# A change to a kernel

A Trainium2 kernel in Tile for eight cores. Each change is traced through the code before it is run; then its result is given, and at the end why.

## The inputs

From the reference program:

~~~python
D_MODEL = 1024
BATCH = 1
SEQ = 256
DEPTH = 2
N_MEM = 256
BLOCK_Q = 128
EPS = 1e-6
ROPE_THETA = 10000.0
DA_HEADS = 4
DA_DIM = 64
DA_QK = DA_HEADS * 2 * DA_DIM
DA_V = DA_HEADS * 2 * DA_DIM
SB_HEADS = 4
SB_DIM = 128
SB_W = SB_HEADS * SB_DIM
GD_HEADS = 4
GD_DIM = 128
GD_W = GD_HEADS * GD_DIM
GD_CONV = 4
GD_CHUNK = 64
N_BRANCH = 3
IN_SPLITS = (DA_QK, DA_QK, DA_V, SB_W, SB_W, SB_W, GD_W, GD_W, GD_W, GD_W, GD_HEADS, GD_HEADS, N_BRANCH * D_MODEL)
D_IN = 2 * DA_QK + DA_V + 3 * SB_W + 4 * GD_W + 2 * GD_HEADS + N_BRANCH * D_MODEL
X_HEADS = 4
X_DIM = 128
X_W = X_HEADS * X_DIM
D_FF_DENSE = 2816
N_EXPERTS = 8
TOP_K = 2
D_FF_EXPERT = 3584
N_DENSE_LAYERS = (DEPTH + 1) // 2
N_MOE_LAYERS = DEPTH // 2
kernel_name = 'hybrid_diff_stickbreak_deltanet_moe'
~~~

The reference program's inputs, by name, type and shape, before any split over the cores:

~~~text
x: bfloat16 [1, 256, 1024]
mem: bfloat16 [1, 256, 1024]
norm_mix: bfloat16 [2, 1024]
w_in: bfloat16 [2, 1024, 8200]
gd_conv: bfloat16 [2, 4, 1536]
lam_q1: bfloat16 [2, 64]
lam_k1: bfloat16 [2, 64]
lam_q2: bfloat16 [2, 64]
lam_k2: bfloat16 [2, 64]
da_subln: bfloat16 [2, 128]
gd_a_log: bfloat16 [2, 4]
gd_dt_bias: bfloat16 [2, 4]
gd_norm: bfloat16 [2, 128]
w_br_a: bfloat16 [2, 512, 1024]
w_br_b: bfloat16 [2, 512, 1024]
w_br_c: bfloat16 [2, 512, 1024]
w_out: bfloat16 [2, 1024, 1024]
norm_x: bfloat16 [2, 1024]
norm_mem: bfloat16 [2, 1024]
w_q_x: bfloat16 [2, 1024, 512]
w_kv_x: bfloat16 [2, 1024, 1024]
w_o_x: bfloat16 [2, 512, 1024]
norm_ffn: bfloat16 [2, 1024]
w_gate_dense: bfloat16 [1, 1024, 2816]
w_up_dense: bfloat16 [1, 1024, 2816]
w_down_dense: bfloat16 [1, 2816, 1024]
w_router: bfloat16 [1, 1024, 8]
w_gate_exp: bfloat16 [1, 8, 1024, 3584]
w_up_exp: bfloat16 [1, 8, 1024, 3584]
w_down_exp: bfloat16 [1, 8, 3584, 1024]
norm_final: bfloat16 [1024]
~~~

## The kernel

This version passes the check below. Parts that the changes do not touch are left out, as marked.

~~~python
import math
import numpy as np
import ml_dtypes
import concourse.bass as bass
import concourse.tile as tile
from concourse import mybir
BF = mybir.dt.bfloat16
F16 = mybir.dt.float16
F32 = mybir.dt.float32
I32 = mybir.dt.int32
A = mybir.AluOpType
AF = mybir.ActivationFunctionType
AX = mybir.AxisListType
ALL = ("core_a", "core_b", "hbm")
GRP = [list(range(8))]
EPS = 1e-6
NEG = -1.0e30
RS128 = 128.0 ** -0.5
def input_shard_spec():
    return {
        "w_br_a": (None, None, ALL),
        "w_br_b": (None, None, ALL),
# ... lines 23 to 36 left out
def _tables():
# ... lines 38 to 46 left out
        same = (i[:, None] // (2 * s)) == (i[None, :] // (2 * s))
# ... lines 48 to 63 left out
    C = np.zeros((128, 256), np.float32)
    S = np.zeros((128, 256), np.float32)
    for p in range(128):
        C[p] = c[:, p % 32]
        S[p] = -s[:, p % 32] if (p % 64) < 32 else s[:, p % 32]
    t["rope"] = np.concatenate([C, S], axis=1)
    t["ropeh"] = np.stack([np.concatenate([C[:, h * 128:h * 128 + 128], S[:, h * 128:h * 128 + 128]], 1) for h in range(2)]).reshape(256, 256)
    t["iota"] = np.tile(np.arange(256, dtype=np.float32)[None], (128, 1))
    t["eye8"] = np.eye(8, dtype=np.float32)
    return t
def kernel(tc, ins, outs):
    nc = tc.nc
    out = outs[0]
    pid = nc.partition_id()
# ... lines 78 to 82 left out
    def table(name, dt):
        key = (name, dt)
        if key not in tb:
            arr = tabs[name]
            if dt == BF:
                arr = arr.astype(ml_dtypes.bfloat16)
            elif dt == F16:
                arr = arr.astype(np.float16)
            tb[key] = nc.inline_tensor(np.ascontiguousarray(arr), name=f"tab_{name}_{dt.name if hasattr(dt, 'name') else dt}".replace(".", "_"))
        return tb[key]
    from contextlib import ExitStack
    es = ExitStack()
    with es:
        reg = es.enter_context(tc.sbuf_pool(name="reg", bufs=1))
        pp = es.enter_context(tc.psum_pool(name="ps", bufs=4))
        flip = [0]
        def PS(shape, dt=F32, tag=None):
            if tag is None:
                flip[0] ^= 1
                tag = "go"[flip[0]]
            return pp.tile(shape, dt, tag="ps" + tag, name="ps" + tag)
        def PG(shape, dt=F32):
            return PS(shape, dt, "g")
        def PO(shape, dt=F32):
            return PS(shape, dt, "o")
        KB = 1024
        SLOT = 24 * KB
        BYTES = {BF: 2, F16: 2, F32: 4, I32: 4}
        def R(shape, dt, name, off):
            return reg.tile(shape, dt, name=name, offset=off)
        class Area:
            def __init__(self, base, limit):
                self.base, self.cur, self.limit, self.memo = base, base, limit, {}
            def __call__(self, shape, dt, name, tag=None):
                tag = tag or name
                n = BYTES[dt]
# ... lines 119 to 128 left out
        LOW = 7 * SLOT
        TOP = LOW + 39 * KB + 768
        CT = Area(LOW, LOW + 11 * KB)
        MA = Area(LOW + 11 * KB, TOP)
        MIX = Area(5 * SLOT, 7 * SLOT)
        FFA = Area(5 * SLOT, 7 * SLOT)
        agC = MA([128, 8, 296], BF, "agC0", "agC")
        MB = Area(LOW + 11 * KB + 4736, TOP)
        AG = {"agA", "agB", "agC", "agD"}
        class _W:
            cur = MIX
        area = _W()
        def W(shape, dt, name, tag=None):
            if tag in AG and area.cur is not MB or tag == "agC":
                return MA(shape, dt, name, tag)
            return area.cur(shape, dt, name, tag)
        mm = nc.tensor.matmul
        act = nc.scalar.activation
        V = nc.vector
        G = nc.gpsimd
        nc.scalar.preload_act_table_set("natural_log_exp_and_others")
        def after(ins, prev):
            tc.add_manual_dep(ins.ins, prev.ins.name, mybir.DependencyInfo(mybir.DependencyClass.Sync, mybir.DependencyReason.DATA), reason="pace")
        pace = []
        def bulk(out, in_, depth=3):
            d = nc.sync.dma_start(out=out, in_=in_)
            if len(pace) >= depth:
                after(d, pace[-depth])
            pace.append(d)
        identb = CT([128, 128], BF, "identb")
        identh = CT([128, 128], F16, "identh")
        identf = CT([128, 128], F32, "identf")
        U = CT([128, 128], F32, "U")
# ... lines 162 to 167 left out
        onesb = CT([128, 128], BF, "onesb")
        onesf = CT([128, 256], F32, "onesf")
        onehot = CT([128, 8], F32, "onehot")
        epsc = CT([128, 1], F32, "epsc")
        onec = CT([128, 1], F32, "onec")
        cb = MA([128, 4, 128], BF, "cb")
# ... lines 174 to 177 left out
        gtc = CT([128, 24], F32, "gtc")
# ... lines 179 to 184 left out
        nexpA = MA([128, 2], F32, "nexpA")
        sgn = MA([128, 2, 2], F32, "sgn")
        dtv = MA([128, 2, 2, 2], F32, "dtv")
        gfin = CT([128, 1024], BF, "gfin")
        wr = CT([128, 8], BF, "wr")
        wrf = CT([128, 8], F32, "wrf")
        MA.memo["diag"] = (MA.cur, 3 * KB)
        XA = Area(MA.cur, MA.cur + 3 * KB)
        MA.cur += 3 * KB
        xin = R([128, 2, 1024], BF, "xin", 3 * SLOT)
        memin = R([128, 2, 1024], BF, "memin", 3 * SLOT + 4 * KB)
        memg = [R([128, 8, 256], F16, "memg%d" % l, 3 * SLOT + 8 * KB + l * 4 * KB) for l in range(2)]
        xg0 = R([128, 8, 256], F16, "xg0", 3 * SLOT + 16 * KB)
        xown = R([128, 2, 128], BF, "xown", 3 * SLOT + 20 * KB)
        S = nc.sync
        S.dma_start(out=rows[0:8, :], in_=ins["norm_mix"][0].rearrange("(a p) -> a p", p=128))
        for b in range(2):
            S.dma_start(out=xin[:, b, :], in_=ins["x"][0, b * 128:(b + 1) * 128, :])
        S.dma_start(out=cb[:], in_=table("cb", BF)[:, :].rearrange("p (a q) -> p a q", a=4))
        for s3 in (1, 0, 2):
            S.dma_start(out=rowc[s3 * 4:s3 * 4 + 4, :], in_=ins["gd_conv"][0, :, bass.ds(s3 * 512 + g * 128, 128)])
# ... lines 206 to 208 left out
        G.dma_start(out=rowb[0:16, :], in_=ins["norm_mem"][:, :].rearrange("l (a p) -> (l a) p", p=128))
        G.dma_start(out=rowb[16:18, :], in_=ins["da_subln"][:, :])
        G.dma_start(out=rowb[18:20, :], in_=ins["gd_norm"][:, :])
        G.dma_start(out=rowb[20:21, :], in_=ins["norm_mix"][1:2, bass.ds(pid * 128, 128)])
        G.dma_start(out=rowb[21:23, :], in_=ins["norm_x"][:, :])
        G.dma_start(out=rowb[23:25, :], in_=ins["norm_ffn"][:, :])
        V.tensor_copy(identb[:], cb[:, 0, :])
        mtri = cb[:, 2, :]
        V.tensor_copy(identh[:], cb[:, 0, :])
        V.tensor_copy(identf[:], cb[:, 0, :])
        V.tensor_copy(U[:], cb[:, 1, :])
        V.tensor_copy(lneg[:], cb[:, 3, :])
        win = ins["w_in"]
        lw = {}
        def load_layer_win(l, base):
            d = {}
            DM = (lambda out, in_: bulk(out, in_, 2)) if l else (lambda out, in_: nc.sync.dma_start(out=out, in_=in_))
            wgd = R([128, 4, 8, 128], BF, f"wgd{l}", base)
            wab = R([128, 8, 8], BF, f"wab{l}", base + 8 * KB)
            wv = R([128, 8, 2, 128], BF, f"wv{l}", base + 8 * KB + 128)
            wsb = R([128, 2, 8, 128], BF, f"wsb{l}", base + 12 * KB + 128)
            wda = R([128, 2, 8, 128], BF, f"wda{l}", base + 16 * KB + 128)
            wga = R([128, 3, 8, 128], BF, f"wga{l}", base + 20 * KB + 128)
            wdsw = R([128, 2, 8, 128], BF, f"wdsw{l}", base + 26 * KB + 128)
            def ld(dst, off):
                DM(out=dst, in_=win[l, :, bass.ds(off, 128)].rearrange("(k p) n -> p k n", p=128))
            for i, o in enumerate((3584, 3072)):
                ld(wgd[:, i], o + g * 128)
            if l == 0:
                nc.sync.dma_start(out=lvl[:], in_=table("lvl", F16)[:, :, :])
            DM(out=wab[:], in_=win[l, :, 5120:5128].rearrange("(k p) n -> p k n", p=128))
            ld(wgd[:, 2], 4096 + g * 128)
            ld(wsb[:, 0], 1536 + g * 128)
            ld(wsb[:, 1], 2048 + g * 128)
            if l == 0:
                nc.sync.dma_start(out=msb[:], in_=table("msb", BF)[hs, :].rearrange("p (b q) -> p b q", b=2))
            ld(wv[:, :, 0, :], 2560 + g * 128)
            ld(wv[:, :, 1, :], 1024 + g * 128)
            if l == 0:
                nc.sync.dma_start(out=rope[:], in_=table("rope", F32)[:, :])
                nc.sync.dma_start(out=mda[:], in_=table("mda", BF)[hs, :])
                for i, nme in enumerate(("lam_q1", "lam_k1", "lam_q2", "lam_k2")):
                    nc.sync.dma_start(out=lamv[:, i], in_=ins[nme][:, :].rearrange("l d -> (l d)").unsqueeze(0).to_broadcast([128, 128]).rearrange("p (l d) -> p l d", l=2))
            ld(wda[:, 0], 0 + g * 128)
            ld(wda[:, 1], 512 + g * 128)
            ld(wgd[:, 3], 4608 + g * 128)
            d.update(wgd=wgd, wab=wab, wv=wv, wsb=wsb, wda=wda, wga=wga, wdsw=wdsw, ldg=lambda: [ld(wga[:, i], 5128 + i * 1024 + pid * 128) for i in range(3)])
            return d
        def load_layer_small(l, base):
            d = {}
            DM = (lambda out, in_: bulk(out, in_, 2)) if l else (lambda out, in_: nc.sync.dma_start(out=out, in_=in_))
# ... lines 260 to 270 left out
        def load_wkv(l):
            wkv = R([128, 2, 8, 128], BF, f"wkv{l}", 4 * SLOT + 4 * KB + l * 4 * KB)
            for i in range(2):
                nc.sync.dma_start(out=wkv[:, i], in_=ins["w_kv_x"][l, :, bass.ds(i * 512 + g * 128, 128)].rearrange("(k p) n -> p k n", p=128))
            return wkv
        lw[0] = load_layer_win(0, 0)
        V.memset(onesb[:], 1.0)
        V.memset(onesf[:], 1.0)
        V.memset(epsc[:], EPS)
        V.memset(onec[:], 1.0)
# ... lines 281 to 285 left out
        S.dma_start(out=xown[:], in_=ins["x"][0, :, bass.ds(pid * 128, 128)].rearrange("(b p) d -> p b d", p=128))
        nc.sync.dma_start(out=memin[:], in_=ins["mem"][0].rearrange("(b p) d -> p b d", p=128))
        wkvs = [load_wkv(0), load_wkv(1)]
        FC = [(0, 128), (128, 128), (256, 96)]
# ... lines 290 to 294 left out
        for i, (o, n) in enumerate(FC):
            nc.sync.dma_start(out=wfd[0:n, i, :], in_=ins["w_down_dense"][0, o:o + n, :])
        S.dma_start(out=onehot[:], in_=table("eye8", F32)[bass.ds(pid, 1), :].to_broadcast([128, 8]))
        S.dma_start(out=iota[:], in_=table("iota", F32)[:, :])
        S.dma_start(out=gfin[:], in_=ins["norm_final"][:].unsqueeze(0).to_broadcast([128, 1024]))
        S.dma_start(out=wr[:], in_=ins["w_router"][0])
        for l in (1,):
            for s3 in range(3):
                S.dma_start(out=rowc[l * 12 + s3 * 4:l * 12 + s3 * 4 + 4, :], in_=ins["gd_conv"][l, :, bass.ds(s3 * 512 + g * 128, 128)])
        def moe_load(i):
            sl = [4, 3, 2, 0, 5, 6, 1][i]
            a = R([128, 8, 512], BF, f"mg{i}", sl * SLOT)
            b = R([128, 8, 512], BF, f"mu{i}", sl * SLOT + 8 * KB)
            c = R([128, 4, 1024], BF, f"md{i}", sl * SLOT + 16 * KB)
            for q in range(4):
                bulk(a[:, q * 2:q * 2 + 2], ins["w_gate_exp"][0, 0, q * 256:(q + 1) * 256, i * 512:(i + 1) * 512].rearrange("(k p) n -> p k n", p=128))
            for q in range(4):
                bulk(b[:, q * 2:q * 2 + 2], ins["w_up_exp"][0, 0, q * 256:(q + 1) * 256, i * 512:(i + 1) * 512].rearrange("(k p) n -> p k n", p=128))
            for q in range(4):
                bulk(c[:, q], ins["w_down_exp"][0, 0, i * 512 + q * 128:i * 512 + (q + 1) * 128, :])
            mg_.append(a), mu_.append(b), md_.append(c)
        mg_, mu_, md_ = [], [], []
        psg = PG([128, 8], BF)
        nc.tensor.transpose(psg[:], rows[:], identb[0:8, 0:8])
        V.tensor_copy(gt[:, 0:8], psg[:])
        def gains_conv(l):
            ps = PO([128, 24], BF)
            if l == 0:
                nc.tensor.transpose(ps[:, 0:12], rowc[0:12, :], identb[0:12, 0:12])
            else:
                nc.tensor.transpose(ps[:, 0:24], rowc[0:24, :], identb[0:24, 0:24])
            V.tensor_copy(gtc[:, l * 12:l * 12 + 12], ps[:, l * 12:l * 12 + 12])
        def gains_b():
            ps = PO([128, 25], BF)
            nc.tensor.transpose(ps[:], rowb[:], identb[0:25, 0:25])
            V.tensor_copy(gt[:, 8:33], ps[:])
        def gcol(i):
            return gt[:, i:i + 1]
        def rsqrt_act(dst, src, scale):
            act(dst, src, AF.Ln, bias=epsc[:], scale=scale)
            act(dst, dst, AF.Exp, scale=-0.5)
        def sigmoid_act(dst, yc, n=128):
            act(dst, yc, AF.Exp, scale=-1.0)
            act(dst, dst, AF.Ln, bias=onec[0:n])
            act(dst, dst, AF.Exp, scale=-1.0)
        def bcast_rstd(rtok, dst):
            ps = PS([128, 2, 128])
            for b in range(2):
                dg = W([128, 128], F32, "dg", "dg%d" % b)
                V.tensor_scalar(dg[:], identf[:], rtok[:, b:b + 1], None, op0=A.mult)
                mm(ps[:, b, :], onesf[:, 0:128], dg[:], start=True, stop=True)
            V.tensor_copy(dst[:], ps[:].rearrange("p b q -> p (b q)"))
        cnt = [0]
        def exchange(dst, src, pat, kind):
            with tc.collective(replica_groups=GRP, shared_outs=[dst], sems=1) as cc:
                (rs,) = cc.sems
                inc = cc.remote_dma_broadcast_einops(dst, src, remote_sem=rs, **{kind: pat})
                cc.wait_inc(rs, inc, acquire=[dst])
        def dt_prep():
            act(nexpA[:], alog[:, 0, :], AF.Exp)
            V.tensor_scalar(nexpA[:], nexpA[:], -1.0, None, op0=A.mult)
            for l in range(2):
                V.tensor_copy(dtv[:, l, :, 0], alog[:, 1, l:l + 1].to_broadcast([128, 2]))
        def lam_prep():
            G.tensor_tensor(lamp[:], lamv[:, 0:4:2].rearrange("p a l d -> p l a d"), lamv[:, 1:4:2].rearrange("p a l d -> p l a d"), op=A.mult)
            V.tensor_reduce(lams[:], lamp[:], axis=AX.X, op=A.add)
            act(lams[:], lams[:], AF.Exp)
            V.tensor_tensor(neglam[:], lams[:, :, 1], lams[:, :, 0], op=A.subtract)
            LI = [0.8 - 0.6 * math.exp(-0.3 * l) for l in range(2)]
            for l in range(2):
                V.tensor_scalar(neglam[:, l:l + 1], neglam[:, l:l + 1], -LI[l], None, op0=A.add)
                V.tensor_scalar(subg[:, l:l + 1], gcol(24 + l), 1.0 - LI[l], None, op0=A.mult)
        mssq = W([128, 2], F32, "mssq")
        mjunk = R([128, 1024], BF, "mjunk", 4 * SLOT)
        mrt = MA([128, 2], F32, "mrt")
        mrb = W([128, 256], F32, "mrb")
        kT = MA([128, 2, 256], F16, "kT")
        vM = MA([128, 2, 2, 128], F16, "vM")
        def mem_prep():
            for b in range(2):
                act(mjunk[:], memin[:, b, :], AF.Square, accum_out=mssq[:, b:b + 1])
            rsqrt_act(mrt[:], mssq[:], 1.0 / 1024)
            bcast_rstd(mrt, mrb)
            for k in range(8):
                ps = PO([128, 2, 128], BF)
                for b in range(2):
                    nc.tensor.transpose(ps[:, b, :], memin[:, b, k * 128:(k + 1) * 128], identb[:])
                V.tensor_scalar(memg[0][:, k, :], ps[:].rearrange("p b q -> p (b q)"), gcol(8 + k), None, op0=A.mult)
                act(memg[1][:, k, :], ps[:].rearrange("p b q -> p (b q)"), AF.Copy, scale=gcol(16 + k))
        def mem_kv(l):
            w = wkvs[l]
            ps = PS([128, 256])
            for k in range(8):
                mm(ps[:], w[:, 0, k, :], memg[l][:, k, :], start=(k == 0), stop=(k == 7))
            V.tensor_tensor(kT[:, l, :], ps[:], mrb[:], op=A.mult)
            for b in range(2):
                ps = PS([128, 128])
                for k in range(8):
                    mm(ps[:], memg[l][:, k, b * 128:(b + 1) * 128], w[:, 1, k, :], start=(k == 0), stop=(k == 7))
                act(vM[:, l, b, :], ps[:], AF.Copy, scale=mrt[:, b:b + 1])
        xs = CT([128, 256], F32, "xs")
        rt = CT([128, 2], F32, "rt")
# ... lines 397 to 401 left out
        for k in range(8):
# ... lines 403 to 405 left out
            if k in (2, 5):
                act(xg0[:, k, :], ps[:].rearrange("p b q -> p (b q)"), AF.Copy, scale=gcol(k))
            else:
                V.tensor_scalar(xg0[:, k, :], ps[:].rearrange("p b q -> p (b q)"), gcol(k), None, op0=A.mult)
        rsqrt_act(rt[:], xssq[:], 1.0 / 1024)
        bcast_rstd(rt, rb)
        gains_conv(0)
        def own_x():
            ps = PO([128, 2, 128], BF)
            for b in range(2):
                nc.tensor.transpose(ps[:, b, :], xown[:, b, :], identb[:])
            V.tensor_copy(xs[:], ps[:].rearrange("p b q -> p (b q)"))
# ... lines 418 to 421 left out
        def mixer(l, xall, fill=None, mid=None):
            w = lw[l]
            wgd, wab, wv, wsb, wda, wga, wdsw = (w[n] for n in ("wgd", "wab", "wv", "wsb", "wda", "wga", "wdsw"))
            def xgk(k):
                return xall[:, k, :]
            diag = MA([128, 12, 128], F16, "diag%d" % l, "diag")
            for s3 in (1, 0, 2):
                for j in range(4):
                    (V if j % 2 and l == 0 else G).tensor_scalar(diag[:, s3 * 4 + j, :], identh[:], gtc[:, l * 12 + s3 * 4 + j:l * 12 + s3 * 4 + j + 1], None, op0=A.mult)
            def proj(wt, pool=PO, own=False):
                ps = pool([128, 128 if own else 256])
                for k in range(8):
                    mm(ps[:], wt[:, k, :], xgk(k)[:, hs] if own else xgk(k), start=(k == 0), stop=(k == 7))
                return ps
            yc = [W([128, 256], F32, "yc%d" % i) for i in range(3)]
            sg = [W([128, 256], F32, "sc%d" % i) for i in range(3)]
            def conv(i):
                ps = proj(wgd[:, i], PG)
                V.tensor_tensor(pre[:, i, 4:260], ps[:], rb[:], op=A.mult)
                s3 = (1, 0, 2)[i]
                pc = PG([128, 256])
                for j in range(4):
                    mm(pc[:], diag[:, s3 * 4 + j, :], pre[:, i, 1 + j:257 + j], start=(j == 0), stop=(j == 3))
                V.tensor_scalar(yc[i][:], pc[:], -44.0, None, op0=A.max)
            def l2n(i):
                y = yc[i]
                V.tensor_tensor(y[:], y[:], sg[i][:], op=A.mult)
                sq = W([128, 256], BF, "sq%d" % i)
                V.tensor_tensor(sq[:], y[:], y[:], op=A.mult)
                psn = PG([128, 256])
                mm(psn[:], onesb[:], sq[:], start=True, stop=True)
                rsqrt_act(sg[i][:], psn[:], 1.0)
# ... lines 454 to 491 left out
            E = W([128, 3, 128], F32, "E")
# ... lines 493 to 499 left out
            NT = W([128, 3, 128], F16, "NT")
            V.scalar_tensor_tensor(NT[:], psG[:], -1.0, E[:], op0=A.mult, op1=A.mult)
            NTd = NT[:, 0:3:2, :]
            TT = W([128, 2, 128], F16, "TTa")
# ... lines 504 to 519 left out
            T = W([128, 2, 128], F16, "Ta")
            V.tensor_copy(T[:], pst[:])
            def ev(dst, ps):
                V.tensor_copy(dst[:, 0, :], ps[:, 0, :])
                act(dst[:, 1, :], ps[:, 1, :], AF.Copy)
            for k in range(6):
# ... lines 526 to 528 left out
                X = W([128, 2, 128], F16, "X", "X%d" % (k % 2))
# ... lines 530 to 540 left out
                if k < 5:
                    T = W([128, 2, 128], F16, "T", "T%s" % ("b" if k % 2 == 0 else "a"))
                    ev(T, psT)
                TT = W([128, 2, 128], F16, "TT", "TT%s" % ("b" if k % 2 == 0 else "a"))
# ... lines 545 to 553 left out
            AT = W([128, 3, 128], F16, "AT")
# ... lines 555 to 680 left out
            for i in range(3):
                ps = proj(wga[:, i])
                V.tensor_tensor(ga[:, i, :], ps[:], rb[:], op=A.mult)
                V.tensor_scalar(ga[:, i, :], ga[:, i, :], -44.0, None, op0=A.max)
                sigmoid_act(ga[:, i, :], ga[:, i, :])
            og = W([128, 8, 2, 128], F16, "og", "agA")
            exchange(og[:].rearrange("p r a t -> p r (a t)"), omine[:, 0:2, :].rearrange("p a t -> p (a t)"), "R p f -> S p R f", "repeat")
            ogc = W([128, 8, 128], F16, "ogc", "agD")
            exchange(ogc[:], omine[:, 2, :], "R p f -> S p R f", "repeat")
            if fill:
                fill()
            wbr = w["wbr"]
            macc = W([128, 3, 256], F32, "macc", "NTm")
            for i in range(3):
# ... lines 695 to 700 left out
            mm_ = W([128, 256], F16, "mm_")
            V.tensor_tensor(mm_[:], macc[:, 0, :], macc[:, 2, :], op=A.add)
            mg = W([128, 8, 256], F16, "mg", "agB")
            exchange(mg[:], mm_[:], "R p f -> S p R f", "repeat")
            psx = PS([128, 256])
            for k in range(8):
                mm(psx[:], w["wo"][:, k, :], mg[:, k, :], start=(k == 0), stop=(k == 7))
            V.tensor_tensor(xs[:], xs[:], psx[:], op=A.add)
        sqx = CT([128, 256], BF, "sqx")
        def send_x(gi, dt, tag):
            snd = CT([128, 132], F32, "snd" + tag, "snd")
            act(snd[:, 0:128].bitcast(dt), xs[:], AF.Copy, scale=gcol(gi))
            V.tensor_tensor(sqx[:], xs[:], xs[:], op=A.mult)
            ps = PS([128, 2])
            for b in range(2):
                mm(ps[:, b:b + 1], sqx[:, b * 128:(b + 1) * 128], onesb[:, 0:1], start=True, stop=True)
            V.memset(snd[:, 130:132], 0.0)
            V.tensor_copy(snd[:, 128:130], ps[:])
            rcv = W([128, 8, 132], F32, "rcv" + tag, "agC")
            exchange(rcv[:], snd[:], "R p f -> S p R f", "repeat")
            ss = W([128, 2], F32, "ss")
            V.tensor_reduce(ss[:], rcv[:, :, 128:130].rearrange("p r b -> p b r"), axis=AX.X, op=A.add)
            rsqrt_act(rt[:], ss[:], 1.0 / 1024)
            return rcv[:, :, 0:128].bitcast(dt)
        def xattn(l, rcv, dt):
            w = lw[l]
            psq = PS([128, 128])
            for k in range(8):
                mm(psq[:], w["wq"][:, k, :], rcv[:, k, hs], start=(k == 0), stop=(k == 7))
            qx = W([128, 128], dt, "qx%d" % l, "qx")
            V.tensor_copy(qx[:], psq[:])
            psS = PS([128, 256])
            mm(psS[:], qx[:], kT[:, l, :], start=True, stop=True)
            scl = W([128, 1], F32, "scl")
            V.tensor_scalar(scl[:], rt[:, bass.ds(half, 1)], RS128, None, op0=A.mult)
            mx = W([128, 1], F32, "mxx")
            V.tensor_reduce(mx[:], psS[:], axis=AX.X, op=A.max)
            V.scalar_tensor_tensor(mx[:], mx[:], -1.0, scl[:], op0=A.mult, op1=A.mult)
            pe = W([128, 256], F32, "pex")
            sm = W([128, 1], F32, "smx")
            act(pe[:], psS[:], AF.Exp, bias=mx[:], scale=scl[:], accum_out=sm[:])
            V.reciprocal(sm[:], sm[:])
            pn = W([128, 256], F16, "pn")
            V.tensor_scalar(pn[:], pe[:], sm[:], None, op0=A.mult)
            pst = PS([128, 2, 128], F16)
            for b in range(2):
                nc.tensor.transpose(pst[:, b, :], pn[:, b * 128:(b + 1) * 128], identh[:])
            pT = W([128, 2, 128], F16, "pT")
            V.tensor_copy(pT[:], pst[:])
            pso = PS([128, 128])
            for b in range(2):
                mm(pso[:], vM[:, l, b, :], pT[:, b, :], start=(b == 0), stop=(b == 1))
            ox = W([128, 128], F16, "ox")
            V.tensor_copy(ox[:], pso[:])
            oxg = W([128, 8, 128], F16, "oxg", "agA")
            exchange(oxg[:], ox[:], "R p f -> S p R f", "repeat")
            psx = PS([128, 2, 128])
            for h in range(4):
                mm(psx[:], w["wox"][:, h, :], oxg[:, 2 * h:2 * h + 2, :], start=(h == 0), stop=(h == 3))
            V.tensor_tensor(xs[:], xs[:], psx[:].rearrange("p b q -> p (b q)"), op=A.add)
        def ffn0(rcv):
            bcast_rstd(rt, rb)
            hid = W([128, 3, 256], BF, "hid")
            for i, (o, n) in enumerate(FC):
                pg = PS([128, 256])
                pu = PS([128, 256])
                for k in range(8):
                    mm(pg[0:n, :], wfg[:, k, o:o + n], rcv[:, k, :], start=(k == 0), stop=(k == 7))
                for k in range(8):
                    mm(pu[0:n, :], wfu[:, k, o:o + n], rcv[:, k, :], start=(k == 0), stop=(k == 7))
                gN = W([128, 256], F32, "gN", "gN%d" % (i % 2))
                uN = W([128, 256], F32, "uN", "uN%d" % (i % 2))
                V.tensor_tensor(gN[0:n, :], pg[0:n, :], rb[0:n, :], op=A.mult)
                V.tensor_scalar(gN[0:n, :], gN[0:n, :], -44.0, None, op0=A.max)
                gS = W([128, 256], F32, "gS", "gS%d" % (i % 2))
                sigmoid_act(gS[0:n, :], gN[0:n, :], n)
                V.tensor_tensor(gN[0:n, :], gN[0:n, :], gS[0:n, :], op=A.mult)
                V.tensor_tensor(uN[0:n, :], pu[0:n, :], rb[0:n, :], op=A.mult)
                V.tensor_tensor(hid[0:n, i, :], gN[0:n, :], uN[0:n, :], op=A.mult)
            part = W([128, 8, 256], BF, "part", "agB")
            for d in range(0, 8, 2):
                ps = PS([128, 2, 256])
                for dd in range(2):
                    for i, (o, n) in enumerate(FC):
                        mm(ps[:, dd, :], wfd[0:n, i, (d + dd) * 128:(d + dd + 1) * 128], hid[0:n, i, :], start=(i == 0), stop=(i == 2))
                if d % 4 == 0:
                    V.tensor_copy(part[:, d:d + 2, :], ps[:])
                else:
                    act(part[:, d:d + 2, :], ps[:], AF.Copy)
            rp = W([128, 8, 256], BF, "rp", "agA")
            exchange(rp[:], part[:], "R p S f -> S p R f", "rearrange")
            ps = PS([128, 256])
            for r in range(8):
                mm(ps[:], identb[:], rp[:, r, :], start=(r == 0), stop=(r == 7))
            V.tensor_tensor(xs[:], xs[:], ps[:], op=A.add)
        def fill0():
            own_x()
            mem_prep()
            mem_kv(0)
            mem_kv(1)
        def mid0():
            gains_b()
            lam_prep()
# ... lines 804 to 810 left out
        area.cur = XA
        rcv = send_x(29, F16, "x0")
        xattn(0, rcv, F16)
        rcv = send_x(31, F16, "f0")
        moe_load(0)
        moe_load(1)
        area.cur = FFA
        ffn0(rcv)
        moe_load(2)
        area.cur = XA
        rcv = send_x(28, BF, "m1")
        area.cur = MIX
        bcast_rstd(rt, rb)
        mixer(1, rcv)
        moe_load(3)
        area.cur = XA
# ... lines 827 to 830 left out
        area.cur = MB
# ... lines 832 to 845 left out
        for b in range(2):
            nc.tensor.transpose(pst[:, b, :], x2h[:, b * 128:(b + 1) * 128], identb[:])
        act(snd[:, 0:128].bitcast(BF), pst[:].rearrange("p b q -> p (b q)"), AF.Copy)
        rcm = W([128, 8, 148], F32, "rcm", "agC")
        exchange(rcm[:], snd[:], "R p f -> S p R f", "repeat")
        psxt = PS([128, 2, 128])
        for b in range(2):
            nc.tensor.transpose(psxt[:, b, :], xs[:, b * 128:(b + 1) * 128], identf[:])
        xtok = CT([128, 2, 128], F32, "xtok")
        act(xtok[:], psxt[:], AF.Copy)
        lg = W([128, 2, 9], F32, "lg")
        V.tensor_reduce(lg[:].rearrange("p b e -> p (b e)"), rcm[:, :, 128:146].rearrange("p r e -> p e r"), axis=AX.X, op=A.add)
        rsqrt_act(rt[:], lg[:, :, 8], 1.0 / 1024)
        lgs = W([128, 2, 8], F32, "lgs")
        V.tensor_tensor(lgs[:], lg[:, :, 0:8], rt[:].unsqueeze(2).to_broadcast([128, 2, 8]), op=A.mult)
        m8 = W([128, 2, 8], F32, "m8")
        for b in range(2):
            V.max(m8[:, b, :], lgs[:, b, :])
        le = W([128, 2, 8], F32, "le")
        V.tensor_tensor(le[:], lgs[:], onehot[:].unsqueeze(1).to_broadcast([128, 2, 8]), op=A.mult)
        l1 = W([128, 2], F32, "l1")
        V.tensor_reduce(l1[:], le[:], axis=AX.X, op=A.add)
        cw = W([128, 6, 2], F32, "cw")
        V.tensor_tensor(cw[:, 0, :], m8[:, :, 1], m8[:, :, 0], op=A.subtract)
        act(cw[:, 0, :], cw[:, 0, :], AF.Exp)
        V.tensor_scalar(cw[:, 1, :], cw[:, 0, :], 1.0, None, op0=A.add)
        V.reciprocal(cw[:, 1, :], cw[:, 1, :])
        V.tensor_tensor(cw[:, 0, :], cw[:, 0, :], cw[:, 1, :], op=A.mult)
        V.tensor_tensor(cw[:, 1, :], cw[:, 1, :], cw[:, 0, :], op=A.subtract)
        V.tensor_tensor(cw[:, 2, :], l1[:], m8[:, :, 0], op=A.is_ge)
        V.tensor_tensor(cw[:, 3, :], l1[:], m8[:, :, 1], op=A.is_ge)
        V.tensor_tensor(cw[:, 1, :], cw[:, 1, :], cw[:, 2, :], op=A.mult)
        V.tensor_tensor(cw[:, 1, :], cw[:, 1, :], cw[:, 0, :], op=A.add)
        V.tensor_tensor(cw[:, 1, :], cw[:, 1, :], cw[:, 3, :], op=A.mult)
        V.tensor_tensor(cw[:, 4, :], rt[:], cw[:, 3, :], op=A.mult)
        psp = PS([128, 4])
        sel = cw[:, 3, :]
        mm(psp[:, 0:1], U[:], sel[:, 0:1], start=True, stop=True)
        mm(psp[:, 1:2], onesf[:, 0:128], sel[:, 0:1], start=True, stop=False)
        mm(psp[:, 1:2], U[:], sel[:, 1:2], start=False, stop=True)
        mm(psp[:, 2:3], onesf[:, 0:128], sel[:, 0:1], start=True, stop=False)
        mm(psp[:, 2:3], onesf[:, 0:128], sel[:, 1:2], start=False, stop=True)
        pos = W([128, 2], F32, "pos")
        V.tensor_scalar(pos[:], psp[:, 0:2], -1.0, None, op0=A.add)
        cnti = W([128, 1], I32, "cnti")
        V.tensor_copy(cnti[:], psp[:, 2:3])
        mpart = W([128, 8, 2, 128], BF, "mpart")
        hg = W([128, 8, 128], BF, "hg")
        PwT = W([128, 2, 128], F16, "PwT")
        def moe_gather(blk):
            P = W([128, 2, 128], F16, "P")
            Pw = W([128, 2, 128], F16, "Pw")
            for b in range(2):
                V.tensor_scalar(P[:, b, :], iota[:, blk * 128:(blk + 1) * 128], pos[:, b:b + 1], cw[:, 4, b:b + 1], op0=A.is_equal, op1=A.mult)
            for kk in range(2):
                ps = PO([128, 4, 128])
                for k4 in range(4):
                    k = kk * 4 + k4
                    for b in range(2):
                        mm(ps[:, k4, :], rcm[:, k, 0:128].bitcast(BF)[:, b * 128:(b + 1) * 128], P[:, b, :], start=(b == 0), stop=(b == 1))
                (V.tensor_copy if kk == 0 else G_copy)(hg[:, kk * 4:kk * 4 + 4, :], ps[:])
            for b in range(2):
                V.tensor_scalar(Pw[:, b, :], iota[:, blk * 128:(blk + 1) * 128], pos[:, b:b + 1], cw[:, 1, b:b + 1], op0=A.is_equal, op1=A.mult)
            pst = PG([128, 2, 128], F16)
            for b in range(2):
                nc.tensor.transpose(pst[:, b, :], Pw[:, b, :], identh[:])
            V.tensor_copy(PwT[:], pst[:])
        def moe_ffn(blk, hg, PwT, C):
            hidm = W([128, 28, C], BF, "hidm")
            for i in range(7):
                pg = PO([128, 4, C])
                pu = PO([128, 4, C])
                for f in range(4):
                    for k in range(8):
                        mm(pg[:, f, :], mg_[i][:, k, f * 128:(f + 1) * 128], hg[:, k, 0:C], start=(k == 0), stop=(k == 7))
                for f in range(4):
                    for k in range(8):
                        mm(pu[:, f, :], mu_[i][:, k, f * 128:(f + 1) * 128], hg[:, k, 0:C], start=(k == 0), stop=(k == 7))
                sg = W([128, 4, C], F32, "sg", "sg%d" % (i % 2))
                act(sg[:], pg[:], AF.Silu)
                V.tensor_tensor(hidm[:, i * 4:i * 4 + 4, :], sg[:], pu[:], op=A.mult)
            psy = [PG([C, 512]), PG([C, 512])]
            for i in range(7):
                for f in range(4):
                    for n in range(2):
                        mm(psy[n][:], hidm[:, i * 4 + f, :], md_[i][:, f, n * 512:(n + 1) * 512], start=(i == 0 and f == 0), stop=(i == 6 and f == 3))
            y = W([C, 1024], BF, "y")
            V.tensor_copy(y[:, 0:512], psy[0][:])
            act(y[:, 512:1024], psy[1][:], AF.Copy)
            for n in range(2):
                for b in range(2):
                    ps = PO([128, 4, 128])
                    mm(ps[:].rearrange("p f t -> p (f t)"), PwT[0:C, b, :], y[:, n * 512:(n + 1) * 512], start=True, stop=True)
                    dst = mpart[:, n * 4:n * 4 + 4, b, :]
                    if blk == 0:
                        (V.tensor_copy if b == 0 else G_copy)(dst, ps[:])
                    else:
                        V.tensor_tensor(dst, dst, ps[:], op=A.add)
        def G_copy(o, i):
            act(o, i, AF.Copy)
        cv = nc.values_load(cnti[0:1, 0:1], min_val=0, max_val=256)
        moe_gather(0)
        with tc.If(cv > 96) as cond:
            nc.scalar.preload_act_table_set("silu_and_others")
            moe_ffn(0, hg, PwT, 128)
            with tc.If(cv > 128):
                nc.scalar.preload_act_table_set("silu_and_others")
                moe_gather(1)
                moe_ffn(1, hg, PwT, 128)
        with cond.Else():
            nc.scalar.preload_act_table_set("silu_and_others")
            moe_ffn(0, hg, PwT, 96)
        nc.scalar.preload_act_table_set("natural_log_exp_and_others")
        rpm = R([128, 8, 2, 128], BF, "rpm", 0)
        exchange(rpm[:].rearrange("p r b f -> p r (b f)"), mpart[:].rearrange("p r b f -> p r (b f)"), "R p S f -> S p R f", "rearrange")
        ps = PS([128, 256])
        for r in range(8):
            mm(ps[:], identb[:], rpm[:, r].rearrange("p b f -> p (b f)"), start=(r == 0), stop=(r == 7))
        V.tensor_tensor(xtok[:].rearrange("p b f -> p (b f)"), xtok[:].rearrange("p b f -> p (b f)"), ps[:], op=A.add)
        fs = CT([128, 132], F32, "fs", "snd")
        V.memset(fs[:, 130:132], 0.0)
        G.tensor_copy(fs[:, 0:128].bitcast(BF), xtok[:].rearrange("p b f -> p (b f)"))
        fj = W([128, 2, 128], F32, "fj")
        fss = W([128, 2], F32, "fss")
        for b in range(2):
            act(fj[:, b, :], xtok[:, b, :], AF.Square, accum_out=fss[:, b:b + 1])
        V.tensor_copy(fs[:, 128:130], fss[:])
        fr = R([128, 8, 132], F32, "fr", 8 * KB)
        exchange(fr[:], fs[:], "R p f -> S p R f", "repeat")
        V.tensor_reduce(fss[:], fr[:, :, 128:130].rearrange("p r b -> p b r"), axis=AX.X, op=A.add)
        rsqrt_act(rt[:], fss[:], 1.0 / 1024)
        fo = R([128, 2, 1024], BF, "fo", 16 * KB)
        for b in range(2):
            V.scalar_tensor_tensor(fo[:, b, :].rearrange("p (r f) -> p r f", r=8), fr[:, :, b * 64:(b + 1) * 64].bitcast(BF), rt[:, b:b + 1], gfin[:].rearrange("p (r f) -> p r f", r=8), op0=A.mult, op1=A.mult)
            nc.sync.dma_start(out=out[0, b * 128:(b + 1) * 128, :], in_=fo[:, b, :])
~~~

## The check

Each version is built for the chip and then run in the instruction-level simulator with its race detector on. The run must end, and the outputs must be finite and agree with the reference within bounds. A version can fail by a data race, a semaphore race, a deadlock, NaN or inf, wrong values, a read of memory that it has not written, or a refusal by the build. The simulator fills memory that was never written with NaN and refuses most reads of bytes that still belong to an earlier tile. Tile gives a tile its slot at its first write; tiles of one tag take their slots in the order in which the code first writes them, while other ready work may be reordered; a deadlock over slots is found when the kernel is built.

## Change 1, to the kernel above

~~~diff
--- before.py
+++ after.py
@@ -185,7 +185,7 @@
         nexpA = MA([128, 2], F32, "nexpA")
         sgn = MA([128, 2, 2], F32, "sgn")
         dtv = MA([128, 2, 2, 2], F32, "dtv")
-        gfin = CT([128, 1024], BF, "gfin")
+        gfin = CT([128, 128], BF, "gfin")
         wr = CT([128, 8], BF, "wr")
         wrf = CT([128, 8], F32, "wrf")
         MA.memo["diag"] = (MA.cur, 3 * KB)
@@ -197,6 +197,16 @@
         xg0 = R([128, 8, 256], F16, "xg0", 3 * SLOT + 16 * KB)
         xown = R([128, 2, 128], BF, "xown", 3 * SLOT + 20 * KB)
         S = nc.sync
+        V.memset(onesb[:], 1.0)
+        G.memset(identb[:], 0.0)
+        G.affine_select(out=identb[:], in_=identb[:], compare_op=A.not_equal, fill=1.0, base=0, pattern=[[-1, 128]], channel_multiplier=1)
+        V.tensor_copy(identh[:], identb[:])
+        V.tensor_copy(identf[:], identb[:])
+        def warm(n, rhs, tag=None):
+            ps = PS([128, 256], F32, tag)
+            for _ in range(n):
+                mm(ps[:, 0:rhs.shape[-1]], onesb[:], rhs, start=True, stop=True)
+        warm(40, onesb[:], "o")
         S.dma_start(out=rows[0:8, :], in_=ins["norm_mix"][0].rearrange("(a p) -> a p", p=128))
         for b in range(2):
             S.dma_start(out=xin[:, b, :], in_=ins["x"][0, b * 128:(b + 1) * 128, :])
@@ -212,10 +222,7 @@
         G.dma_start(out=rowb[20:21, :], in_=ins["norm_mix"][1:2, bass.ds(pid * 128, 128)])
         G.dma_start(out=rowb[21:23, :], in_=ins["norm_x"][:, :])
         G.dma_start(out=rowb[23:25, :], in_=ins["norm_ffn"][:, :])
-        V.tensor_copy(identb[:], cb[:, 0, :])
         mtri = cb[:, 2, :]
-        V.tensor_copy(identh[:], cb[:, 0, :])
-        V.tensor_copy(identf[:], cb[:, 0, :])
         V.tensor_copy(U[:], cb[:, 1, :])
         V.tensor_copy(lneg[:], cb[:, 3, :])
         win = ins["w_in"]
@@ -274,7 +281,6 @@
                 nc.sync.dma_start(out=wkv[:, i], in_=ins["w_kv_x"][l, :, bass.ds(i * 512 + g * 128, 128)].rearrange("(k p) n -> p k n", p=128))
             return wkv
         lw[0] = load_layer_win(0, 0)
-        V.memset(onesb[:], 1.0)
         V.memset(onesf[:], 1.0)
         V.memset(epsc[:], EPS)
         V.memset(onec[:], 1.0)
@@ -296,13 +302,13 @@
             nc.sync.dma_start(out=wfd[0:n, i, :], in_=ins["w_down_dense"][0, o:o + n, :])
         S.dma_start(out=onehot[:], in_=table("eye8", F32)[bass.ds(pid, 1), :].to_broadcast([128, 8]))
         S.dma_start(out=iota[:], in_=table("iota", F32)[:, :])
-        S.dma_start(out=gfin[:], in_=ins["norm_final"][:].unsqueeze(0).to_broadcast([128, 1024]))
+        S.dma_start(out=gfin[:], in_=ins["norm_final"][bass.ds(pid * 128, 128)].unsqueeze(0).to_broadcast([128, 128]))
         S.dma_start(out=wr[:], in_=ins["w_router"][0])
         for l in (1,):
             for s3 in range(3):
                 S.dma_start(out=rowc[l * 12 + s3 * 4:l * 12 + s3 * 4 + 4, :], in_=ins["gd_conv"][l, :, bass.ds(s3 * 512 + g * 128, 128)])
         def moe_load(i):
-            sl = [4, 3, 2, 0, 5, 6, 1][i]
+            sl = {0: 4, 1: 3, 2: 2, 3: 0, 4: 5, 5: 6, 6: 1}[i]
             a = R([128, 8, 512], BF, f"mg{i}", sl * SLOT)
             b = R([128, 8, 512], BF, f"mu{i}", sl * SLOT + 8 * KB)
             c = R([128, 4, 1024], BF, f"md{i}", sl * SLOT + 16 * KB)
@@ -312,8 +318,8 @@
                 bulk(b[:, q * 2:q * 2 + 2], ins["w_up_exp"][0, 0, q * 256:(q + 1) * 256, i * 512:(i + 1) * 512].rearrange("(k p) n -> p k n", p=128))
             for q in range(4):
                 bulk(c[:, q], ins["w_down_exp"][0, 0, i * 512 + q * 128:i * 512 + (q + 1) * 128, :])
-            mg_.append(a), mu_.append(b), md_.append(c)
-        mg_, mu_, md_ = [], [], []
+            mg_[i], mu_[i], md_[i] = a, b, c
+        mg_, mu_, md_ = {}, {}, {}
         psg = PG([128, 8], BF)
         nc.tensor.transpose(psg[:], rows[:], identb[0:8, 0:8])
         V.tensor_copy(gt[:, 0:8], psg[:])
@@ -364,16 +370,18 @@
             for l in range(2):
                 V.tensor_scalar(neglam[:, l:l + 1], neglam[:, l:l + 1], -LI[l], None, op0=A.add)
                 V.tensor_scalar(subg[:, l:l + 1], gcol(24 + l), 1.0 - LI[l], None, op0=A.mult)
-        mssq = W([128, 2], F32, "mssq")
+        mssq = W([128, 2, 2], F32, "mssq")
         mjunk = R([128, 1024], BF, "mjunk", 4 * SLOT)
         mrt = MA([128, 2], F32, "mrt")
-        mrb = W([128, 256], F32, "mrb")
+        mrb = R([128, 256], F32, "mrb", 4 * SLOT + 13 * KB)
         kT = MA([128, 2, 256], F16, "kT")
         vM = MA([128, 2, 2, 128], F16, "vM")
         def mem_prep():
             for b in range(2):
-                act(mjunk[:], memin[:, b, :], AF.Square, accum_out=mssq[:, b:b + 1])
-            rsqrt_act(mrt[:], mssq[:], 1.0 / 1024)
+                for c in range(2):
+                    act(mjunk[:, 0:512], memin[:, b, c * 512:(c + 1) * 512], AF.Square, accum_out=mssq[:, c, b:b + 1])
+            V.tensor_tensor(mssq[:, 0, :], mssq[:, 0, :], mssq[:, 1, :], op=A.add)
+            rsqrt_act(mrt[:], mssq[:, 0, :], 1.0 / 1024)
             bcast_rstd(mrt, mrb)
             for k in range(8):
                 ps = PO([128, 2, 128], BF)
@@ -407,9 +415,10 @@
                 act(xg0[:, k, :], ps[:].rearrange("p b q -> p (b q)"), AF.Copy, scale=gcol(k))
             else:
                 V.tensor_scalar(xg0[:, k, :], ps[:].rearrange("p b q -> p (b q)"), gcol(k), None, op0=A.mult)
+            if k == 5:
+                gains_conv(0)
         rsqrt_act(rt[:], xssq[:], 1.0 / 1024)
         bcast_rstd(rt, rb)
-        gains_conv(0)
         def own_x():
             ps = PO([128, 2, 128], BF)
             for b in range(2):
@@ -427,7 +436,7 @@
             diag = MA([128, 12, 128], F16, "diag%d" % l, "diag")
             for s3 in (1, 0, 2):
                 for j in range(4):
-                    (V if j % 2 and l == 0 else G).tensor_scalar(diag[:, s3 * 4 + j, :], identh[:], gtc[:, l * 12 + s3 * 4 + j:l * 12 + s3 * 4 + j + 1], None, op0=A.mult)
+                    (V if s3 < 2 and l == 0 else G).tensor_scalar(diag[:, s3 * 4 + j, :], identh[:], gtc[:, l * 12 + s3 * 4 + j:l * 12 + s3 * 4 + j + 1], None, op0=A.mult)
             def proj(wt, pool=PO, own=False):
                 ps = pool([128, 128 if own else 256])
                 for k in range(8):
@@ -683,12 +692,13 @@
                 V.tensor_tensor(ga[:, i, :], ps[:], rb[:], op=A.mult)
                 V.tensor_scalar(ga[:, i, :], ga[:, i, :], -44.0, None, op0=A.max)
                 sigmoid_act(ga[:, i, :], ga[:, i, :])
+            if fill:
+                fill()
             og = W([128, 8, 2, 128], F16, "og", "agA")
             exchange(og[:].rearrange("p r a t -> p r (a t)"), omine[:, 0:2, :].rearrange("p a t -> p (a t)"), "R p f -> S p R f", "repeat")
             ogc = W([128, 8, 128], F16, "ogc", "agD")
             exchange(ogc[:], omine[:, 2, :], "R p f -> S p R f", "repeat")
-            if fill:
-                fill()
+            warm(24, omine[:, 2, :])
             wbr = w["wbr"]
             macc = W([128, 3, 256], F32, "macc", "NTm")
             for i in range(3):
@@ -702,6 +712,7 @@
             V.tensor_tensor(mm_[:], macc[:, 0, :], macc[:, 2, :], op=A.add)
             mg = W([128, 8, 256], F16, "mg", "agB")
             exchange(mg[:], mm_[:], "R p f -> S p R f", "repeat")
+            warm(14, mm_[:])
             psx = PS([128, 256])
             for k in range(8):
                 mm(psx[:], w["wo"][:, k, :], mg[:, k, :], start=(k == 0), stop=(k == 7))
@@ -718,6 +729,7 @@
             V.tensor_copy(snd[:, 128:130], ps[:])
             rcv = W([128, 8, 132], F32, "rcv" + tag, "agC")
             exchange(rcv[:], snd[:], "R p f -> S p R f", "repeat")
+            warm(14, sqx[:])
             ss = W([128, 2], F32, "ss")
             V.tensor_reduce(ss[:], rcv[:, :, 128:130].rearrange("p r b -> p b r"), axis=AX.X, op=A.add)
             rsqrt_act(rt[:], ss[:], 1.0 / 1024)
@@ -754,6 +766,7 @@
             V.tensor_copy(ox[:], pso[:])
             oxg = W([128, 8, 128], F16, "oxg", "agA")
             exchange(oxg[:], ox[:], "R p f -> S p R f", "repeat")
+            warm(24, ox[:])
             psx = PS([128, 2, 128])
             for h in range(4):
                 mm(psx[:], w["wox"][:, h, :], oxg[:, 2 * h:2 * h + 2, :], start=(h == 0), stop=(h == 3))
@@ -789,6 +802,7 @@
                     act(part[:, d:d + 2, :], ps[:], AF.Copy)
             rp = W([128, 8, 256], BF, "rp", "agA")
             exchange(rp[:], part[:], "R p S f -> S p R f", "rearrange")
+            mem_kv(1)
             ps = PS([128, 256])
             for r in range(8):
                 mm(ps[:], identb[:], rp[:, r, :], start=(r == 0), stop=(r == 7))
@@ -797,7 +811,6 @@
             own_x()
             mem_prep()
             mem_kv(0)
-            mem_kv(1)
         def mid0():
             gains_b()
             lam_prep()
@@ -812,10 +825,10 @@
         rcv = send_x(29, F16, "x0")
         xattn(0, rcv, F16)
         rcv = send_x(31, F16, "f0")
+        area.cur = FFA
+        ffn0(rcv)
         moe_load(0)
         moe_load(1)
-        area.cur = FFA
-        ffn0(rcv)
         moe_load(2)
         area.cur = XA
         rcv = send_x(28, BF, "m1")
@@ -848,6 +861,7 @@
         act(snd[:, 0:128].bitcast(BF), pst[:].rearrange("p b q -> p (b q)"), AF.Copy)
         rcm = W([128, 8, 148], F32, "rcm", "agC")
         exchange(rcm[:], snd[:], "R p f -> S p R f", "repeat")
+        warm(24, sqx[:])
         psxt = PS([128, 2, 128])
         for b in range(2):
             nc.tensor.transpose(psxt[:, b, :], xs[:, b * 128:(b + 1) * 128], identf[:])
@@ -856,39 +870,39 @@
         lg = W([128, 2, 9], F32, "lg")
         V.tensor_reduce(lg[:].rearrange("p b e -> p (b e)"), rcm[:, :, 128:146].rearrange("p r e -> p e r"), axis=AX.X, op=A.add)
         rsqrt_act(rt[:], lg[:, :, 8], 1.0 / 1024)
-        lgs = W([128, 2, 8], F32, "lgs")
-        V.tensor_tensor(lgs[:], lg[:, :, 0:8], rt[:].unsqueeze(2).to_broadcast([128, 2, 8]), op=A.mult)
+        le = W([128, 2, 8], F32, "le")
+        V.tensor_tensor(le[:], lg[:, :, 0:8], onehot[:].unsqueeze(1).to_broadcast([128, 2, 8]), op=A.mult)
         m8 = W([128, 2, 8], F32, "m8")
         for b in range(2):
-            V.max(m8[:, b, :], lgs[:, b, :])
-        le = W([128, 2, 8], F32, "le")
-        V.tensor_tensor(le[:], lgs[:], onehot[:].unsqueeze(1).to_broadcast([128, 2, 8]), op=A.mult)
+            V.max(m8[:, b, :], lg[:, b, 0:8])
         l1 = W([128, 2], F32, "l1")
         V.tensor_reduce(l1[:], le[:], axis=AX.X, op=A.add)
         cw = W([128, 6, 2], F32, "cw")
-        V.tensor_tensor(cw[:, 0, :], m8[:, :, 1], m8[:, :, 0], op=A.subtract)
-        act(cw[:, 0, :], cw[:, 0, :], AF.Exp)
-        V.tensor_scalar(cw[:, 1, :], cw[:, 0, :], 1.0, None, op0=A.add)
-        V.reciprocal(cw[:, 1, :], cw[:, 1, :])
-        V.tensor_tensor(cw[:, 0, :], cw[:, 0, :], cw[:, 1, :], op=A.mult)
-        V.tensor_tensor(cw[:, 1, :], cw[:, 1, :], cw[:, 0, :], op=A.subtract)
-        V.tensor_tensor(cw[:, 2, :], l1[:], m8[:, :, 0], op=A.is_ge)
         V.tensor_tensor(cw[:, 3, :], l1[:], m8[:, :, 1], op=A.is_ge)
-        V.tensor_tensor(cw[:, 1, :], cw[:, 1, :], cw[:, 2, :], op=A.mult)
-        V.tensor_tensor(cw[:, 1, :], cw[:, 1, :], cw[:, 0, :], op=A.add)
-        V.tensor_tensor(cw[:, 1, :], cw[:, 1, :], cw[:, 3, :], op=A.mult)
-        V.tensor_tensor(cw[:, 4, :], rt[:], cw[:, 3, :], op=A.mult)
-        psp = PS([128, 4])
+        psp = PG([128, 4])
         sel = cw[:, 3, :]
+        mm(psp[:, 2:3], onesf[:, 0:128], sel[:, 0:1], start=True, stop=False)
+        mm(psp[:, 2:3], onesf[:, 0:128], sel[:, 1:2], start=False, stop=True)
         mm(psp[:, 0:1], U[:], sel[:, 0:1], start=True, stop=True)
         mm(psp[:, 1:2], onesf[:, 0:128], sel[:, 0:1], start=True, stop=False)
         mm(psp[:, 1:2], U[:], sel[:, 1:2], start=False, stop=True)
-        mm(psp[:, 2:3], onesf[:, 0:128], sel[:, 0:1], start=True, stop=False)
-        mm(psp[:, 2:3], onesf[:, 0:128], sel[:, 1:2], start=False, stop=True)
+        V.tensor_tensor(cw[:, 4, :], rt[:], cw[:, 3, :], op=A.mult)
+        cnti = W([128, 1], I32, "cnti")
+        V.tensor_copy(cnti[:], psp[:, 2:3])
         pos = W([128, 2], F32, "pos")
         V.tensor_scalar(pos[:], psp[:, 0:2], -1.0, None, op0=A.add)
-        cnti = W([128, 1], I32, "cnti")
-        V.tensor_copy(cnti[:], psp[:, 2:3])
+        def combine_weights():
+            V.tensor_tensor(cw[:, 0, :], m8[:, :, 1], m8[:, :, 0], op=A.subtract)
+            V.tensor_tensor(cw[:, 0, :], cw[:, 0, :], rt[:], op=A.mult)
+            act(cw[:, 0, :], cw[:, 0, :], AF.Exp)
+            V.tensor_scalar(cw[:, 1, :], cw[:, 0, :], 1.0, None, op0=A.add)
+            V.reciprocal(cw[:, 1, :], cw[:, 1, :])
+            V.tensor_tensor(cw[:, 0, :], cw[:, 0, :], cw[:, 1, :], op=A.mult)
+            V.tensor_tensor(cw[:, 1, :], cw[:, 1, :], cw[:, 0, :], op=A.subtract)
+            V.tensor_tensor(cw[:, 2, :], l1[:], m8[:, :, 0], op=A.is_ge)
+            V.tensor_tensor(cw[:, 1, :], cw[:, 1, :], cw[:, 2, :], op=A.mult)
+            V.tensor_tensor(cw[:, 1, :], cw[:, 1, :], cw[:, 0, :], op=A.add)
+            V.tensor_tensor(cw[:, 1, :], cw[:, 1, :], cw[:, 3, :], op=A.mult)
         mpart = W([128, 8, 2, 128], BF, "mpart")
         hg = W([128, 8, 128], BF, "hg")
         PwT = W([128, 2, 128], F16, "PwT")
@@ -904,6 +918,8 @@
                     for b in range(2):
                         mm(ps[:, k4, :], rcm[:, k, 0:128].bitcast(BF)[:, b * 128:(b + 1) * 128], P[:, b, :], start=(b == 0), stop=(b == 1))
                 (V.tensor_copy if kk == 0 else G_copy)(hg[:, kk * 4:kk * 4 + 4, :], ps[:])
+            if blk == 0:
+                combine_weights()
             for b in range(2):
                 V.tensor_scalar(Pw[:, b, :], iota[:, blk * 128:(blk + 1) * 128], pos[:, b:b + 1], cw[:, 1, b:b + 1], op0=A.is_equal, op1=A.mult)
             pst = PG([128, 2, 128], F16)
@@ -945,7 +961,7 @@
             act(o, i, AF.Copy)
         cv = nc.values_load(cnti[0:1, 0:1], min_val=0, max_val=256)
         moe_gather(0)
-        with tc.If(cv > 96) as cond:
+        with tc.If(cv > 96, preferred_fallthrough_block=False) as cond:
             nc.scalar.preload_act_table_set("silu_and_others")
             moe_ffn(0, hg, PwT, 128)
             with tc.If(cv > 128):
@@ -955,7 +971,7 @@
         with cond.Else():
             nc.scalar.preload_act_table_set("silu_and_others")
             moe_ffn(0, hg, PwT, 96)
-        nc.scalar.preload_act_table_set("natural_log_exp_and_others")
+        tc.keep_in_program_order(nc.scalar.preload_act_table_set("natural_log_exp_and_others"))
         rpm = R([128, 8, 2, 128], BF, "rpm", 0)
         exchange(rpm[:].rearrange("p r b f -> p r (b f)"), mpart[:].rearrange("p r b f -> p r (b f)"), "R p S f -> S p R f", "rearrange")
         ps = PS([128, 256])
@@ -964,7 +980,7 @@
         V.tensor_tensor(xtok[:].rearrange("p b f -> p (b f)"), xtok[:].rearrange("p b f -> p (b f)"), ps[:], op=A.add)
         fs = CT([128, 132], F32, "fs", "snd")
         V.memset(fs[:, 130:132], 0.0)
-        G.tensor_copy(fs[:, 0:128].bitcast(BF), xtok[:].rearrange("p b f -> p (b f)"))
+        G.tensor_tensor(fs[:, 0:128].bitcast(BF).rearrange("p (b f) -> p b f", b=2), xtok[:], gfin[:].unsqueeze(1).to_broadcast([128, 2, 128]), op=A.mult)
         fj = W([128, 2, 128], F32, "fj")
         fss = W([128, 2], F32, "fss")
         for b in range(2):
@@ -976,5 +992,10 @@
         rsqrt_act(rt[:], fss[:], 1.0 / 1024)
         fo = R([128, 2, 1024], BF, "fo", 16 * KB)
         for b in range(2):
-            V.scalar_tensor_tensor(fo[:, b, :].rearrange("p (r f) -> p r f", r=8), fr[:, :, b * 64:(b + 1) * 64].bitcast(BF), rt[:, b:b + 1], gfin[:].rearrange("p (r f) -> p r f", r=8), op0=A.mult, op1=A.mult)
+            src = fr[:, :, b * 64:(b + 1) * 64].bitcast(BF)
+            dst = fo[:, b, :].rearrange("p (r f) -> p r f", r=8)
+            if b == 0:
+                V.tensor_scalar(dst, src, rt[:, b:b + 1], None, op0=A.mult)
+            else:
+                act(dst, src, AF.Copy, scale=rt[:, b:b + 1])
             nc.sync.dma_start(out=out[0, b * 128:(b + 1) * 128, :], in_=fo[:, b, :])
~~~

### Trace

**Step 1, the diff in order.**
- `gfin` shrinks from [128,1024] to [128,128] in CT.
- `identb`, `identh` and `identf` are built on chip instead of from `cb`. `warm` is new and is called with 40 matmuls on tag `pso`.
- `gfin` is loaded from `norm_final` at `pid * 128`.
- `sl` and the lists `mg_`, `mu_`, `md_` become dicts.
- `mssq` becomes [128,2,2]; `mrb` moves from MIX to `4 * SLOT + 13 * KB`; squares are summed in halves.
- `gains_conv(0)` moves to k == 5. The V/G split of `diag` changes.
- `fill()` moves before the `og` exchange. `warm` follows `ogc`, `mg`, `rcv`, `oxg` and `rcm`.
- `mem_kv(1)` moves from `fill0` into `ffn0`. `moe_load(0)` and `moe_load(1)` move behind `ffn0`.
- The router uses unscaled logits, `psp` becomes PG with its matmuls reordered, and `combine_weights` is deferred.
- `If` gets a keyword, the last preload is wrapped, and the final gain moves to the sender.

**Step 2, the identity.** `G.memset(identb[:], 0.0)` writes every byte. `affine_select` evaluates p − j: at p=0, j=0 it is 0, so `not_equal` is false and 1.0 is filled. At p=0, j=1 it is −1, so the old 0 stays. At p=127, j=127 it is 0 again. The result is the identity, in SBUF, on GpSimd, and each partition reads only itself. `identh` and `identf` are V copies after it. The first transpose, on `rows`, comes later in code, so Tile records the dependency. 0 and 1 are exact in all three dtypes.

**Step 3, `warm`.** `PS`, `mm` and `onesb` exist before the first call, and `V.memset(onesb[:], 1.0)` precedes it. Output [128,256] F32 is 1 KiB, inside a bank. For `omine[:, 2, :]` and `ox`, 128 columns are written; for `mm_` and `sqx`, 256. Is a BF stationary with an F16 moving operand accepted? The existing `mm(ps[:], w[:, 0, k, :], memg[l][:, k, :], ...)` has exactly that pair. Each matmul is start and stop, so no sum is continued, and the unread columns never reach a consumer.

Could unread tiles exhaust slots? Each call takes one slot and its release depends only on its own matmuls; these wait for `rhs`, which is written earlier. After `ogc`, `omine` is already the source of the exchange, and after `rcv`, `sqx` already fed `mm(ps[:, b:b + 1], ...)`. For `rcm`, `sqx` was at least written by the preceding `send_x`. The warm matmuls do not wait on the exchange before them, so they close no cycle across the cores. Calls without a tag toggle `flip`, changing which tag later `PS` tiles take, yet each tag keeps 4 slots and no printed code holds more than two of a tag across a wait on another.

**Step 4, `mem_prep`.** For b=0, c=0 the sum of `memin[:, 0, 0:512]` goes to `mssq[:, 0, 0:1]`; c=1 puts 512:1024 in `mssq[:, 1, 0:1]`; b=1 fills column 1. All four entries are written before the add over [128,2]. `mrt` takes the sum with scale 1/1024, the same mean. `mjunk[:, 0:512]` is write-only junk.

**Step 5, does `mem_kv(1)` still find its data in `ffn0`?** It reads `wkv1`, `memg[1]`, `mrb`, `mrt`.
- `wkv1` is at slot 4, 8 to 12 KiB.
- `memg[1]` is at slot 3, 12 to 16 KiB.
- `mrb` is 1 KiB at slot 4, 13 to 14 KiB, above `wkv1` and above `mjunk` (0 to 2 KiB).
- `mrt` is in MA and permanent.

With `mrb` still in MIX, `ffn0` would reuse its bytes, because `FFA = Area(5 * SLOT, 7 * SLOT)` is the same range; the move takes it out. `moe_load(0)` overwrites slot 4 and `moe_load(1)` slot 3, but both now follow `ffn0(rcv)`, hence follow the reads. The guess from the passing version above is that `wfg`, `wfu` and `wfd` cannot lie in those slots; the lines that place them are left out. Whether a layer-0 tile from the omitted `load_layer_small` covers 13 to 14 KiB cannot be seen, and no failure is built on it.

**Step 6, consumers of `mem_kv(1)`.** `kT[:, 1]` and `vM[:, 1]` are read by `xattn` of layer 1, which can only follow `mixer(1, rcv)`. Layer 0 reads index 0, written by `mem_kv(0)` in `fill0`. Inside `ffn0` the call stands between the exchange and the sum over `rp`; its PSUM tiles are evacuated by V and ACT and need nothing from `rp`. No slot cycle.

**Step 7, the moved `fill` and `gains_conv`.** `own_x` writes `xs` before its first update at the end of `mixer`. `og` and `ogc` do not touch what `fill` uses. `gains_conv(0)` reads `rowc[0:12]` and writes `gtc` before `mixer` builds `diag`. Its `ps` is local, so the loop's own is untouched. For l=0, s3 of 1 and 0 go to V and 2 to G; all twelve entries remain covered.

**Step 8, later loads.** `sl` maps 0..6 to the same slots, and each dict entry is stored at its index. `bulk` keeps program order in `pace`, so each manual edge still points backwards. `moe_load(2)` stays behind `ffn0`.

**Step 9, router values.** `rt` is positive, so `V.max` over `lg[:, b, 0:8]` (8 elements) ranks as before. `l1` is one logit plus zeros, so `is_ge` against `m8` is exact. `(m8_1 - m8_0) * rt` restores the scale before Exp. Who writes `cw[:, 1]` before `Pw`? `combine_weights()` at blk == 0, before the `Pw` loop; blk 1 reuses it. `P` needs `iota`, `cw[:, 4]` and `pos`, all written earlier. The Exp feeds `PwT`, read inside the `If`, so it precedes the block with its silu load.

**Step 10, `psp`.** Could a start clear another group? The Trainium skill (PSUM) says `first_mm` clears bits over the bank, not data. Column 2 runs start then accumulate and is finished; column 0 is one matmul; column 1 runs start then accumulate. No group is open when another starts, in the written order, and the skill states matmuls complete in issue order.

**Step 11, the ending.** Each core holds features `pid*128` to `pid*128+127` in `xtok`, and `gfin` has the same slice. `fs` bytes 0 to 511 are 256 BF values, viewed (b f), matching [128,2,128]. GpSimd touches SBUF only. `fss` squares the ungained `xtok`, as RMS needs. On receipt `src` and `dst` are both [128,8,128]; b=0 multiplies on V, b=1 on ACT with `AF.Copy` and a [128,1] scale, a form `mem_kv` already uses. Only the place of one bf16 rounding differs.

**Step 12, names not shown.** `preferred_fallthrough_block` and `tc.keep_in_program_order` are builder features; the Trainium skill does not say anything of them. They remain a small risk of refusal.

**Step 13, weighing.** No step led to a failure. The riskiest new access is `mem_kv(1)` reading `mrb`, `wkv1` and `memg[1]` late. It is closed by `ffn0(rcv)` standing before `moe_load(0)`, and by the new offset of `mrb`. The residual doubt is the unseen tiles around slot 4 and the two builder names. The forecast is a pass.

Verdict before the run: it passes the check (chance of passing: 82 in 100).

### Result

The version passed the check.

## Why change 1 passed

A near version deadlocked:

~~~text
concourse.bass_interp.DeadlockException: Deadlock detected!
Tile mu1_1272 (needed by I-1280, InstDMACopy from kernel.py::154) is waiting for a slot of tag 'offset=81920 bytes=8192 bufs=1 align_bytes=32' of pool 'reg' (bufs=1); live tiles on the bytes of that tag's free slots: memg1_177.
Tile gN_1313 (needed by I-1315, InstTensorTensor from kernel.py::786) is waiting for a slot of tag 'offset=125440 bytes=1024 bufs=1 align_bytes=32' of pool 'reg' (bufs=1); live tiles on the bytes of that tag's free slots: mrb_321.
[cut]
~~~

From that version to this one:

~~~diff
--- before.py
+++ after.py
@@ -374,5 +374,5 @@
         mjunk = R([128, 1024], BF, "mjunk", 4 * SLOT)
         mrt = MA([128, 2], F32, "mrt")
-        mrb = W([128, 256], F32, "mrb")
+        mrb = R([128, 256], F32, "mrb", 4 * SLOT + 13 * KB)
         kT = MA([128, 2, 256], F16, "kT")
         vM = MA([128, 2, 2, 128], F16, "vM")
@@ -826,8 +826,8 @@
         xattn(0, rcv, F16)
         rcv = send_x(31, F16, "f0")
-        moe_load(1)
         area.cur = FFA
         ffn0(rcv)
         moe_load(0)
+        moe_load(1)
         moe_load(2)
         area.cur = XA
~~~

The easiest place to break is the late `mem_kv(1)` inside `ffn0`. It is the last reader of `mrb` and `memg[1]`, so their bytes stay live until then.

Against the near version, two lines bear on this. `mrb = R([128, 256], F32, "mrb", 4 * SLOT + 13 * KB)` puts `mrb` outside `FFA`, which shares `Area(5 * SLOT, 7 * SLOT)` with `MIX`. `moe_load(1)` now follows `ffn0(rcv)`, hence the last read of `memg[1]`.

The near version had neither. Its message names both waits. Offset 125440 is 5 * SLOT + 2560: two `dg` tiles (1024 bytes) and `hid` (1536) precede `gN`, whose bytes `mrb` still held. Offset 81920 is slot 3 plus 8 KiB, the `mu1` range, which contains `memg1` at 12 to 16 KiB.

Likely closing of the `gN` cycle: `hid` needs `gN`, the `part` PSUM tiles need `hid`, and the PSUM tile of `mem_kv(1)` comes later in its tag's order, so `mrb` is never released. `mu1` likewise waits for `mem_kv(1)`; whether it would deadlock alone was not run.

The deciding rule, a tile keeps its bytes until its last access is done, fits the message, which lists `mrb` and `memg1` as live tiles.

On a chip. No chip run of this version is shown, and a pass in the simulator leaves that open.

The trace in hindsight. The forecast was right. Step 5 decided it: it placed `memg[1]` at 12 to 16 KiB of slot 3 and `mrb` at 13 to 14 KiB of slot 4, both of which recount, and saw that `mrb` in `MIX` would collide with `ffn0`; the near run confirms that. Step 5 calls `mrt` permanent in `MA`, which is too strong: `MB` starts right behind `agC` and covers the rest of `MA`. It does no harm, because `area.cur = MB` comes only after the last read of `mrt` in `mem_kv(1)`.

Step 5's "cannot lie in those slots" about `wfg`, `wfu` and `wfd` was a guess from the passing version, with lines left out. Step 3's `sqx` before `rcm`, its bound of two tiles per tag, and step 7 on `og` also leaned on left-out lines. The pass settles the doubts of steps 5 and 12, unseen tiles near slot 4 and the two builder names, for the build and the simulator only.

To carry over. When a reader is moved later past other allocations, list every tile it reads and check that no tile placed on those bytes must be written before that reader can run.
